# A change to a kernel

A Trainium2 kernel in Tile. Each change is traced through the code before it is run; then its result is given, and at the end why.

## The inputs

From the reference program:

~~~python
D_MODEL = 1024
BATCH = 1
SEQ = 512
DEPTH = 2
GRID_W = 64
PLE_DIM = 256
N_EVEN = (DEPTH + 1) // 2
N_ODD = DEPTH // 2
EPS = 1e-6
RWKV_HEADS = 8
RWKV_HEAD_DIM = 64
RWKV_WIDTH = RWKV_HEADS * RWKV_HEAD_DIM
DECAY_RANK = 64
ICLR_RANK = 64
GATE_RANK = 128
RWKV_SHIFT_COLS = 3 * RWKV_WIDTH + DECAY_RANK + ICLR_RANK
RWKV_COLS = RWKV_SHIFT_COLS + GATE_RANK
RWKV_GN_EPS = 64e-5
HYENA_WIDTH = D_MODEL - RWKV_WIDTH
HYENA_COLS = 3 * HYENA_WIDTH
SHORT_CONV = 3
FILTER_EMB = 17
FILTER_HIDDEN = 64
DECAY_MIN = math.log(1e-2) / 1.5
DECAY_MAX = math.log(1e-2) / 0.3
IN_COLS = RWKV_COLS + HYENA_COLS
NA_HEADS = 16
NA_HEAD_DIM = D_MODEL // NA_HEADS
NA_WIN_ROWS_MAX = 8
NA_WIN_COLS = 16
D_FF = 2816
FFN_CONV = 3
HEAD_DIM = 64
MIX_WIDTH = D_MODEL
N_HEADS_DIL = (MIX_WIDTH // 2) // HEAD_DIM
DIL_CONFIGS = ((128, 1), (512, 4), (2048, 16))
N_HEADS_MLA = (MIX_WIDTH // 2) // HEAD_DIM
MLA_NOPE = HEAD_DIM
MLA_ROPE = HEAD_DIM // 2
MLA_V = HEAD_DIM
Q_LORA = D_MODEL // 4
def setup_inputs(seed=0):
    out = dict(first_inputs(seed))
    for name, value in second_inputs(seed + 1).items():
        if name != "x":
            out[name + "_2"] = value
    return out
def setup_inputs(seed=0):
    import zlib
    import numpy as np
    out = dict(_drawn_inputs(seed))
    spreads = {}
    factors = {'rwkv_w_up': 4.985,
     'rwkv_a0': 4.795,
     'rwkv_k_k': 8.0,
     'rwkv_k_a': 8.0,
     'rwkv_ln_w': 8.0,
     'rwkv_ln_b': 8.0,
     'hy_f_freq': 3.183,
     'na_norm': 8.0,
     'na_q_g': 8.0,
     'na_k_g': 8.0,
     'na_rpb': 6.662,
     'ffn_norm': 3.646,
     'ffn_conv_b': 3.58,
     'ple_norm': 8.0,
     'b_mod_2': 4.707,
     'g_norm_mix_2': 8.0,
     'g_q_dil_2': 8.0,
     'g_k_dil_2': 8.0,
     'g_cq_2': 8.0,
     'w_q_up_2': 3.897,
     'g_ckv_2': 8.0,
     'g_q_nope_2': 23.927,
     'g_q_rope_2': 28.118,
     'g_k_nope_2': 28.326,
     'g_k_rope_2': 26.398,
     'g_norm_mlp_2': 7.566}
    for name, (base, spread) in spreads.items():
        noise = np.random.default_rng([zlib.crc32(name.encode()), seed]).standard_normal(out[name].shape)
        drawn = base * np.exp(spread * noise) if base else spread * noise
        out[name] = jnp.asarray(drawn.astype(out[name].dtype))
    for name, factor in factors.items():
        out[name] = (out[name] * factor).astype(out[name].dtype)
    return out
~~~

## The kernel

This version passes the check below. Parts that the changes do not touch are left out, as marked.

~~~python
import math
from contextlib import ExitStack, contextmanager
import numpy as np
import concourse.bass as bass
import concourse.tile as tile
from concourse import mybir
F32 = mybir.dt.float32
F32R = mybir.dt.float32r
I32 = mybir.dt.int32
AF = mybir.ActivationFunctionType
ALU = mybir.AluOpType
AX = mybir.AxisListType
PSUM = bass.MemoryType.PSUM
P = 128
D = 1024
S = 512
NKD = D // P
DFF = 2816
EPS = 1e-6
# ... lines 20 to 24 left out
        self.cols, self.at = [], {}
# ... lines 26 to 28 left out
        self.at[name] = len(self.cols)
# ... lines 30 to 32 left out
def layout(inp):
# ... lines 34 to 49 left out
    out["na_qk"] = tiles_of(w[:, : 2 * D])
    out["na_v"] = np.ascontiguousarray(
        w[:, 2 * D :].reshape(NKD, P, 2, 512).transpose(2, 0, 1, 3).reshape(16, P, 1, 512)
# ... lines 53 to 55 left out
    vec.add("na_qg", np.tile(a["na_q_g"][0], 2))
    vec.add("na_kg", np.tile(a["na_k_g"][0], 2))
    out["rpb"] = np.ascontiguousarray(np.pad(a["na_rpb"][0].transpose(0, 2, 1), ((0, 0), (8, 8), (0, 0))))
    mask = []
    for c0, k0, n in ((0, 0, 24), (16, 8, 32), (48, 40, 24)):
# ... lines 61 to 63 left out
        mask.append(np.repeat(np.repeat(np.where(ok, 0, -1e30), 8, 0), 8, 1))
# ... lines 65 to 67 left out
    for i in range(2):
# ... lines 69 to 77 left out
        out[f"in_r{i}"] = np.ascontiguousarray(
            np.concatenate([rope, rope[:, sw]], axis=1).reshape(NKD, P, 64).transpose(1, 0, 2)[None]
        )
        out[f"in_v{i}"] = np.ascontiguousarray(w[:, 1024:1536].reshape(NKD, P, 1, 512))
        u = a["w_q_up_2"][i].reshape(256, 8, 96)
        out[f"q_up{i}"] = tiles_of(
# ... lines 84 to 86 left out
        out[f"kn_up{i}"] = tiles_of(np.ascontiguousarray(u[..., :64].reshape(P, 512)))
# ... lines 88 to 96 left out
        vec.add(f"gqr{i}", np.tile(g, 4))
        vec.add(f"gqs{i}", np.tile(g[sw], 4))
# ... lines 99 to 108 left out
    rows = [([2 * j + (p >= 64) for p in range(P)], 64) for j in range(8)]
    rows += [([16] * P, 256), ([17] * P, 128), ([18 if p < 64 else -1 for p in range(P)], 32)]
    rows += [([16 + 4 * j + p // 32 for p in range(P)], 32) for j in range(2)]
    sel = np.zeros((P, len(rows), 32), np.float32)
    cast = np.zeros((64, len(rows), P), np.float32)
    for j, (r, cnt) in enumerate(rows):
# ... lines 115 to 122 left out
    return out, vec.at
def mix_layout(a, out, vec):
# ... lines 125 to 148 left out
    for d, (inc, exc, mid) in enumerate(((i <= j, i < j, i < 32), (i >= j, i > j, i >= 32))):
        for c in (slice(0, 64), slice(64, P)):
# ... lines 151 to 158 left out
    lev.append([m.T for m in lev[0]])
# ... lines 160 to 168 left out
    out["hy_feats"] = np.ascontiguousarray(np.concatenate([t, np.cos(ang64), -np.sin(ang64)], 1).T.astype(f32))
    lo, hi = math.log(1e-2) / 1.5, math.log(1e-2) / 0.3
    deltas = np.abs(np.linspace(lo, hi, 512, dtype=f32))
    decay = np.exp((-t * deltas).astype(np.float64)).astype(f32)
    out["hy_decay"] = np.ascontiguousarray(decay.reshape(4, P, 512).transpose(1, 0, 2))
    n, f = np.arange(S)[:, None], np.arange(S)[None, :]
    th = 2 * math.pi * ((n * f) % (2 * S)) / (2 * S)
    fc, fs = np.cos(th), -np.sin(th)
    fs[:, 0] = (-1.0) ** np.arange(S)
    out["dft_c"], out["dft_s"] = tiles_of(fc.astype(f32)), tiles_of(fs.astype(f32))
# ... lines 179 to 184 stand in the diff
        self.bg = []
        pool = lambda name, **k: ctx.enter_context(tc.tile_pool(name=name, bufs=1, **k))
        self.const = pool("const")
        self.wp = pool("wp")
        self.xp = pool("xp")
        self.dram = pool("dram", space=bass.MemoryType.DRAM)
        nc = self.nc
        self.vecs = self.const.tile([P, ins["vecs"].shape[1]], F32, name="vecs")
# ... lines 193 to 197 left out
        self.weng = nc.gpsimd
# ... lines 199 to 201 left out
    def make_x(self):
        pool = self.ctx.enter_context(self.tc.tile_pool(name="x", bufs=1, side="right"))
        self.x = [pool.tile([P, S], F32, name=f"xr{k}") for k in range(NKD)]
    def load(self):
        self.make_x()
        for k in range(NKD):
            self.nc.scalar.dma_start(self.x[k], self.ins["xT"][:, k])
    def v(self, name, i=0):
        c = self.at[name] + i
        return self.vecs[:, c : c + 1]
# ... lines 212 to 214 left out
    def tmp(self):
        return self.xp.tile([P, S], F32, name="tmp", bufs=3)
    @contextmanager
    def banks(self, **n):
        with self.tc.tile_pool(name="ps", bufs=1, space=PSUM) as self.ps:
            self.nb = n
            yield
    def psum(self, kind="g"):
        return self.ps.tile([P, S], F32, name=f"ps_{kind}", tag=f"ps_{kind}", bufs=self.nb[kind])
    def tick(self, n=1):
        for _ in range(n):
            for g in list(self.bg):
                if next(g, self) is self:
                    self.bg.remove(g)
    def split_weights(self, wd, m, k0, k1):
        nc = self.nc
        n = k1 - k0
        shape = [P, n, wd.shape[3]]
        raw = self.wp.tile(shape, F32, name="raw", tag="raw", bufs=3)
        nc.sync.dma_start(raw, wd[m, :, k0:k1])
        h = self.wp.tile(shape, F32R, name="wh", tag="wh", bufs=self.nw)
        l = self.wp.tile(shape, F32R, name="wl", tag="wl", bufs=self.nw)
        nc.scalar.activation(h, raw, AF.Copy)
        self.weng.tensor_sub(l, raw, h.bitcast(F32))
        return h, l
    def split(self, h, l, src, eng=None):
        nc = self.nc
        nc.scalar.activation(h, src, AF.Copy)
        (eng or nc.vector).tensor_sub(l, src, h.bitcast(F32))
    def mm3(self, out, wh, wl, xh, xl, first, last):
        nc = self.nc
        nc.tensor.matmul(out, wh, xh, start=first, stop=False)
        nc.tensor.matmul(out, wh, xl, start=False, stop=False)
        nc.tensor.matmul(out, wl, xh, start=False, stop=last)
    def gemm(self, wd, ms, xs, evac, k0=0, k1=None, lead=0, tick=1):
        k1 = wd.shape[2] if k1 is None else k1
        ms = list(ms)
        groups = ([ms[:lead]] if lead else []) + [[m] for m in ms[lead:]]
        for g in groups:
            pss = [self.psum() for m in g]
            for c in range(k0, k1, 4):
                n = min(4, k1 - c)
                ws = [self.split_weights(wd, m, c, c + n) for m in g]
                for i in range(n):
                    k = c - k0 + i
                    xh, xl = xs[k]
                    for (h, l), o in zip(ws, pss):
                        self.mm3(o[: wd.shape[3]], h[:, i], l[:, i], xh, xl, k == 0, k == k1 - k0 - 1)
            for m, o in zip(g, pss):
                evac(m, o)
                self.tick(tick)
    def rsqrt(self, out, v, scale, eps, pool, tag, ty=None, op=ALU.add):
        nc = self.nc
        t, y = ty or [pool.tile(list(out.shape), F32, name=f"rs_{c}{tag}", bufs=2) for c in "ty"]
        nc.vector.tensor_scalar(t, v, scale, eps, ALU.mult, op)
        nc.scalar.activation(y, t, AF.Abs_reciprocal_sqrt)
        nc.vector.scalar_tensor_tensor(t, t, -0.5, y, ALU.mult, ALU.mult)
        nc.vector.tensor_mul(t, t, y)
        nc.vector.scalar_tensor_tensor(out, t, 1.5, y, ALU.add, ALU.mult)
# ... lines 274 to 277 left out
    def rms(self, perm=False):
        nc = self.nc
        acc = None
        for k in range(NKD):
            acc = self.add_square(acc, self.xv(k, perm), perm)
        return self.rms_of(acc)
    def add_square(self, acc, x, perm=False):
        nc = self.nc
        sq = self.tmp()
        nc.scalar.activation(self.tv(sq, perm), x, AF.Square)
        if acc is not None:
            nc.gpsimd.tensor_add(sq, sq, acc)
        return sq
    def rms_of(self, acc):
        nc = self.nc
        o = self.psum("a")
# ... lines 294 to 296 left out
        self.rsqrt(rc, o[:, : S // P], 1.0 / D, EPS, self.xp, "n")
        o = self.psum("a")
        for j in range(S // P):
            nc.tensor.matmul(o[:, j * P : (j + 1) * P], rc[:, j : j + 1].to_broadcast([P, P]), self.ident, start=True, stop=True)
        r = self.xp.tile([P, S], F32, name="R", tag="R", bufs=1)
        nc.scalar.activation(r, o, AF.Copy)
        return r, rc
    def scaled_parts(self, g, perm=False):
        nc = self.nc
        return [self.scaled_part(g, k, self.xv(k, perm), perm) for k in range(NKD)]
    def scaled_part(self, g, k, x, perm=False):
# ... lines 308 to 310 left out
        nc.scalar.activation(hv, x, AF.Copy, scale=self.v(g, k))
        nc.vector.scalar_tensor_tensor(lv, x, self.v(g, k), hv.bitcast(F32), ALU.mult, ALU.subtract)
        return h, l
    def ffn(self, i):
# ... lines 315 to 317 left out
        xs = self.scaled_parts(f"ffn_norm{i}")
        R, _ = self.rms()
        with tc.tile_pool(name=f"ffn{i}", bufs=1) as pool:
            def conv(o, m):
                u = pool.tile([P, S], F32, name="u", bufs=3)
                nc.vector.tensor_mul(u, o, R)
# ... lines 324 to 345 left out
    def ple(self, i):
        nc, tc = self.nc, self.tc
        with tc.tile_pool(name=f"ple{i}", bufs=1) as pool:
# ... lines 349 to 353 left out
            xs = self.scaled_parts(f"ple_norm{i}")
            R, _ = self.rms()
# ... lines 356 to 368 left out
    def mod(self):
# ... lines 370 to 376 left out
        self.mpool = self.bgctx.enter_context(self.tc.tile_pool(name="mod", bufs=1))
        self.bg.append(self.mod_steps(act))
        self.edges()
    def mod_steps(self, act):
# ... lines 381 to 383 left out
        def load(n):
            if n < len(steps):
                i, c, k = steps[n]
                ws.append(self.mpool.tile([P, D], F32, name="wmod", tag="wmod", bufs=3))
# ... lines 388 to 415 left out
    def modulated_parts(self, i, c):
        nc = self.nc
        R, _ = self.rms()
        xs = []
# ... lines 420 to 429 left out
    def mlp(self, i):
        nc, tc = self.nc, self.tc
        xs = self.modulated_parts(i, 1)
# ... lines 433 to 449 left out
    def mix(self):
        nc, tc = self.nc, self.tc
        with ExitStack() as ctx:
# ... lines 453 to 460 left out
            xs, acc = [], None
# ... lines 462 to 468 left out
            R, _ = self.rms_of(acc)
            z = {}
            def take(m, o):
                t = zp.tile([P, S + 2], F32, name="z", tag="z", bufs=6)
                nc.gpsimd.memset(t[:, :1], 0.0)
                nc.gpsimd.memset(t[:, S + 1 :], 0.0)
                nc.vector.tensor_mul(t[:, 1 : S + 1], o, R)
                z[m] = t
# ... lines 477 to 490 left out
            rp = ctx.enter_context(tc.tile_pool(name="rwkv", bufs=1, side="right"))
            self.rw_states(rp, c)
            pp = ctx.enter_context(tc.tile_pool(name="rwprep", bufs=1, side="right"))
# ... lines 494 to 505 left out
            fill, prev = filler(), None
            for g in range(8):
# ... lines 508 to 519 left out
                if g == 7:
# ... lines 521 to 523 left out
                    fill = filler2()
# ... lines 525 to 549 left out
    def rw_setup(self, mp):
        nc, ins = self.nc, self.ins
# ... lines 552 to 571 left out
        raw = self.tmp().rearrange("p (a b c) -> p a b c", a=2, b=2)
# ... lines 573 to 606 left out
        gate = [self.xp.tile([P, S], F32R, name="tmp", bufs=3) for i in range(2)]
# ... lines 608 to 613 left out
    def rw_norms(self, mp, c, z):
        nc = self.nc
        ss = self.psum("a")
# ... lines 617 to 621 left out
        c.rs = self.small_rsqrt(ss, mp, "kk", 64.0, 1e-24, ALU.max)
# ... lines 623 to 626 left out
    def rw_prep(self, rp, pp, c, z, p, d):
        nc, ins = self.nc, self.ins
        LOGW = -math.exp(-0.5)
        new = lambda dt=F32: pp.tile([P, S], dt, name="pt", tag="pt", bufs=7)
        raw = pp.tile([P, 2, P], F32, name="upraw", bufs=1)
# ... lines 632 to 643 left out
        sg = new()
        v4 = lambda t: t.rearrange("p (a b) -> p a b", a=4)
        nc.vector.tensor_add(v4(sg), v4(o), w0[:, None, :].to_broadcast([P, 4, P]))
        nc.scalar.activation(sg, sg, AF.Tanh, scale=0.5)
# ... lines 648 to 660 left out
        last, first = (63, 0) if d == 0 else (0, 63)
# ... lines 662 to 665 left out
        nxt, cur = (slice(1, 8), slice(0, 7)) if d == 0 else (slice(0, 7), slice(1, 8))
# ... lines 667 to 677 left out
        nc.scalar.activation(k, a, AF.Identity, scale=c.ka[:, 1, p : p + 1], bias=c.ka[:, 0, p : p + 1])
# ... lines 679 to 710 left out
    def rw_invert(self, rp, c, d, g):
        nc = self.nc
        KR, BK, v = g["KR"], g["BK"], g["v"]
        new = lambda n, b: rp.tile([P, 4, 2, 64], F32, name=n, bufs=b)
# ... lines 715 to 809 left out
    def rw_chain(self, rp, c, g):
# ... lines 811 to 815 left out
        order = range(8) if d == 0 else range(7, -1, -1)
# ... lines 817 to 857 left out
    def rw_out(self, c, p, g, out=None):
# ... lines 859 to 863 left out
        sq, t, gate = self.tmp(), self.tmp(), self.tmp()
# ... lines 865 to 867 left out
        nc.tensor.matmul(o, c.blocks, sq, start=True, stop=True)
# ... lines 869 to 879 left out
    def hy_filter(self, pool):
        nc, ins = self.nc, self.ins
# ... lines 882 to 901 left out
        raw = pool.tile([P, 2], F32, name="altraw")
# ... lines 903 to 905 left out
        for j in range(4):
# ... lines 907 to 909 left out
            for d in range(2):
# ... lines 911 to 914 left out
                sq = pool.tile([P, S], F32, name="sq", bufs=4)
# ... lines 916 to 933 left out
        self.rsqrt(self.hy_n, o[:, :4], 1.0, EPS, pool, "h")
        self.spec = self.dram.tile([2, 4, P, S], F32, name="spec")
        ny = self.psum("c")
# ... lines 937 to 939 left out
        yield
        def store(part, m, o):
            t = pool.tile([P, S], F32, name="pm", bufs=3)
            nc.scalar.activation(t, o, AF.Copy)
            if part == 1 and m == 0:
                nc.scalar.activation(t[:1], ny[:1], AF.Copy)
            nc.gpsimd.dma_start(self.spec[part, m], t)
        for part, wd, parts in ((0, ins["dft_c"], plus), (1, ins["dft_s"], minus)):
            for m in range(4):
                self.gemm(wd, [m], parts, lambda m, o: store(part, m, o), tick=0)
                yield
    def hy_conv(self, pool, xs, R):
        nc = self.nc
        c = {}
        def evac(m, o):
            u = self.tmp()
            nc.vector.tensor_mul(u, o, R)
            part, i = divmod(m, 4)
# ... lines 958 to 964 left out
        for m in range(4):
            for p in (1, 2, 0):
                self.gemm(self.ins["hy_in"], [m + 4 * p], xs, evac)
                yield
    def conv3(self, c, u, w, b, m):
        nc = self.nc
        nc.scalar.activation(c, u, AF.Identity, scale=self.v(f"{w}w1", m), bias=self.v(b, m))
        nc.vector.scalar_tensor_tensor(c[:, 1:], u[:, : S - 1], self.v(f"{w}w0", m), c[:, 1:], ALU.mult, ALU.add)
        nc.vector.scalar_tensor_tensor(c[:, : S - 1], u[:, 1:], self.v(f"{w}w2", m), c[:, : S - 1], ALU.mult, ALU.add)
    def hy_long(self, pool, pp):
# ... lines 975 to 978 left out
        for c in range(4):
            s = t2()
            nc.gpsimd.dma_start(s, self.spill[c])
            o = self.psum()
            for j in range(4):
                nc.tensor.transpose(o[:, j * P : (j + 1) * P], s[:, j * P : (j + 1) * P], self.ident)
            for j in range(4):
                t = slice(c * P, (c + 1) * P)
                self.split(st[j][0][:, t], st[j][1][:, t], o[:, j * P : (j + 1) * P])
        yield
        spec = [self.pair(k) for k in range(NKD)]
        held = {}
        def product(m, i, o):
            t = t2()
            nc.scalar.activation(t, o, AF.Copy)
# ... lines 994 to 997 left out
            kr, ki = self.tmp(), self.tmp()
# ... lines 999 to 1011 left out
            for k, t in ((m, re), (4 + m, a)):
                self.split(*spec[k], t)
        for m in range(4):
            self.gemm(self.ins["dft_c"], [m], st, lambda _, o: product(m, 0, o))
            self.gemm(self.ins["dft_s"], [m], st, lambda _, o: product(m, 1, o))
            yield
        yt = [pt().bitcast(F32) for j in range(4)]
        for m in range(4):
            self.gemm(self.ins["idft"], [m], spec, lambda m, o: nc.scalar.activation(yt[m], o, AF.Copy))
            yield
        outs = []
        for c in range(4):
# ... lines 1024 to 1026 left out
            o = self.psum()
# ... lines 1028 to 1033 left out
            self.split(h, l, s)
            outs.append((h, l))
            if "yb" in self.dbg:
                nc.sync.dma_start(self.dbg["yb"][:, c], s)
        yield outs
    def edges(self):
# ... lines 1040 to 1043 left out
        self.bg.append(self.edge_steps(self.mpool))
    def edge_steps(self, pool):
# ... lines 1046 to 1048 left out
        yield
        for h0 in range(0, 16, 4):
            mst = pool.tile([P, 4, 256], F32, name="mst")
            for i in range(16):
# ... lines 1053 to 1056 left out
                if i % 4 == 3:
                    yield
            nc.scalar.activation(mst, mst, AF.Copy, scale=8.0)
            for h in range(4):
                b = pool.tile([P, 640], F32, name="nb", tag="nb", bufs=2)
# ... lines 1062 to 1064 left out
                yield
    def na(self):
        nc, tc = self.nc, self.tc
        with ExitStack() as ctx:
            pool = ctx.enter_context(tc.tile_pool(name="na", bufs=1))
            raw, rs, sums = {}, {}, {}
            new = lambda: pool.tile([P, S], F32, name="raw", tag="raw", bufs=18)
            vh = [pool.tile([P, D], F32R, name=f"vh{j}") for j in range(4)]
            vl = [pool.tile([P, D], F32R, name=f"vl{j}") for j in range(4)]
            def value(j, o, c):
# ... lines 1075 to 1115 stand in the diff
                nc.vector.tensor_add(x, x, self.tv(o, True))
            es = [[pool.tile([P, P * len(t[4])], F32, name=f"e{b}{j}") for j, t in enumerate(self.TQ)] for b in range(2)]
# ... lines 1118 to 1143 stand in the diff
        nc = self.nc
        bias = pool.tile([P, 640], F32, name="bias", bufs=2)
        nc.sync.dma_start(bias, self.nbias[h])
        qs, kh, kl = self.stacked(q, k, h, pool)
        pth = pool.tile([P, 10, P], F32R, name="pth", bufs=2)
        ptl = pool.tile([P, 10, P], F32R, name="ptl", bufs=2)
        for j, (k0, n, o0, b0, kts) in enumerate(self.TQ):
            o = self.psum("s")
            q = qs[:, j * P : (j + 1) * P]
            nc.tensor.matmul(o[:, :n], q, kh[:, k0 : k0 + n], start=True, stop=False)
# ... lines 1154 to 1160 stand in the diff
            nk = len(kts)
            for t in range(nk):
                nc.tensor.transpose(o[:, t * P : (t + 1) * P], e[:, t * P : (t + 1) * P], self.ident)
            o = o[:, : nk * P].rearrange("p (t c) -> p t c", c=P)
            b = (0, 1, 4, 7)[j]
            b = slice(b, b + 2 * nk - 1, 2)
            nc.scalar.activation(pth[:, b], o, AF.Copy)
            nc.vector.tensor_sub(ptl[:, b], o, pth[:, b].bitcast(F32))
        o = self.psum("o")[:64]
        c = slice(64 * h, 64 * h + 64)
        parts = ((1, 0, 3, 2), (2, 3, 4, 7), (2, 1, 3, 5), (0, 0, 2, 0), (3, 2, 4, 8))
        for i, (k, j0, j1, b) in enumerate(parts):
# ... lines 1173 to 1184 stand in the diff
        nc.sync.dma_start(kh[r2].bitcast(F32), kh[r].bitcast(F32))
        nc.gpsimd.tensor_sub(kl[r], k, kh[r].bitcast(F32))
        nc.sync.dma_start(kl[r2].bitcast(F32), kl[r].bitcast(F32))
# ... lines 1188 to 1200 stand in the diff
        nc = self.nc
        c = self.const
        self.sel = c.tile(list(self.ins["sel"].shape), F32, name="sel")
        nc.sync.dma_start(self.sel, self.ins["sel"])
        self.cast = c.tile(list(self.ins["cast"].shape), F32R, name="cast")
        n = self.cast.shape[1]
        with self.tc.tile_pool(name="setup1", bufs=1) as pool:
            raw = pool.tile([64, n, P], F32, name="castraw")
            nc.sync.dma_start(raw, self.ins["cast"])
            nc.scalar.activation(self.cast, raw, AF.Copy)
    def setup2(self):
        nc = self.nc
        c = self.const2 = self.ctx.enter_context(self.tc.tile_pool(name="const2", bufs=1))
        self.cos = c.tile([P, S], F32, name="cos")
        self.sin = c.tile([P, S], F32, name="sin")
# ... lines 1216 to 1221 left out
        self.bg.append(self.bias_steps(bp, dist, ln))
    def bias_steps(self, pool, dist, ln):
        nc = self.nc
        pi = pool.tile([P, S], I32, name="pi")
        nc.sync.dma_start(pi, self.ins["pos"].to_broadcast([P, S]))
# ... lines 1227 to 1229 left out
        for n, src in (("k", pi), ("q", qi)):
            hi, lo = [pool.tile(list(src.shape), F32, name=f"{n}{i}") for i in range(2)]
            t = pool.tile(list(src.shape), I32, name="ti", bufs=2)
            nc.vector.tensor_scalar(t, src, 12, None, ALU.arith_shift_right)
            nc.vector.tensor_copy(hi, t)
            nc.vector.tensor_scalar(hi, hi, 4096.0, None, ALU.mult)
            t = pool.tile(list(src.shape), I32, name="ti", bufs=2)
            nc.vector.tensor_scalar(t, src, 4095, None, ALU.bitwise_and)
            nc.vector.tensor_copy(lo, t)
            parts += [hi, lo]
            yield
        khi, klo, qhi, qlo = parts
        for j in range(4):
            t = self.tmp()
# ... lines 1244 to 1246 left out
            yield
# ... lines 1248 to 1251 left out
        yield
        nc.scalar.activation(self.sin, ang, AF.Sin, scale=self.v("rope_sign"))
# ... lines 1254 to 1257 left out
        nc.scalar.activation(self.cos, ang, AF.Sin)
        yield
        for h in range(8):
            for j in range(4):
                b = pool.tile([P, S], F32, name="b", tag="b", bufs=2)
                nc.scalar.activation(b, dist[:, j], AF.Copy, scale=-8.0 * 2.0 ** -(h + 1))
                nc.gpsimd.tensor_add(b, b, ln[:, 384 - P * j :][:, :S])
                nc.sync.dma_start(self.dbias[h, j], b)
                yield
    def reduce_turns(self, ang, pool, shape):
        nc = self.nc
        n = pool.tile(shape, F32, name="turns", bufs=2)
        big = 12582912.0
        nc.vector.tensor_scalar(n, ang, 1 / (2 * math.pi), big, ALU.mult, ALU.add)
        nc.vector.tensor_scalar(n, n, -big, None, ALU.add)
        rest = 2 * math.pi
        for bits in (5, 13, 21, None):
            part = rest if bits is None else math.floor(rest * 2.0**bits) / 2.0**bits
            rest -= part
            nc.vector.scalar_tensor_tensor(ang, n, -part, ang, ALU.mult, ALU.add)
        nc.vector.tensor_scalar(ang, ang, 3.1415925, -3.1415925, ALU.min, ALU.max)
# ... lines 1279 to 1288 stand in the diff
        return rs
    def cast_rows(self, rs, j, kind="a"):
        o = self.psum(kind)
        self.nc.tensor.matmul(o, self.cast[:, j], rs, start=True, stop=True)
        return o
    def by_token(self, wd, xs, put):
        nk = len(xs)
        for js in ([[j] for j in range(4)] if nk == 1 else [range(4)]):
            pss = [self.psum() for _ in js]
            for k in range(nk):
                if k or not js[0]:
                    wh, wl = self.split_weights(wd, k, 0, 1)
                xh, xl = xs[k]
                for j, o in zip(js, pss):
                    t = slice(j * P, (j + 1) * P)
                    self.mm3(o, xh[:, t], xl[:, t], wh[:, 0], wl[:, 0], k == 0, k == nk - 1)
            for j, o in zip(js, pss):
                put(j, o)
                self.tick()
    def values(self, wd, xs, pool):
        vs = []
        def put(j, o):
            h = pool.tile([P, S], F32R, name="vh", tag="vh", bufs=8)
            l = pool.tile([P, S], F32R, name="vl", tag="vl", bufs=8)
            self.split(h, l, o)
            vs.append((h, l))
        self.by_token(wd, xs, put)
        return vs
    def head(self, scores, scale, vs, col, pool, put):
        nc = self.nc
        out = self.psum("o")[:64]
        for half in range(2):
            pth = pool.tile([P, 2, 4, P], F32R, name="pth", bufs=2)
            ptl = pool.tile([P, 2, 4, P], F32R, name="ptl", bufs=2)
            for jj in range(2):
                s, mx = scores(2 * half + jj)
                e = pool.tile([P, S], F32, name="e", bufs=3)
                self.probabilities(e, s, mx, scale, pool, nc.scalar if jj else nc.vector)
                o = self.psum("t")
                for k in range(4):
                    nc.tensor.transpose(o[:, k * P : (k + 1) * P], e[:, k * P : (k + 1) * P], self.ident)
                nc.scalar.activation(pth[:, jj], o, AF.Copy)
                nc.vector.tensor_sub(ptl[:, jj], o, pth[:, jj].bitcast(F32))
            w = slice(half * 256, half * 256 + 256)
            for k, (vh, vl) in enumerate(vs):
                v = slice(col, col + 64)
                self.mm3(out[:, w], vh[:, v], vl[:, v], pth[:, :, k], ptl[:, :, k], k == 0, k == 3)
        put(out)
    def attn(self, i):
        nc, tc = self.nc, self.tc
        with ExitStack() as ctx:
            pool = ctx.enter_context(tc.tile_pool(name=f"attn{i}", bufs=1))
# ... lines 1341 to 1353 stand in the diff
                ss = self.psum("a")
                self.gemm(self.ins[f"in_f{i}"], range(3), xs, lambda m, o: take(m, o, pat[m], ss, m == 0), lead=3)
                self.gemm(self.ins[f"in_r{i}"], [0], xs, lambda m, o: take("r", o, 10, ss, rows=64))
                self.gemm(self.ins[f"in_f{i}"], range(3, 11), xs, lambda m, o: take(m, o, pat[m], ss, False, m == 10))
                rs = self.small_rsqrt(ss, pool, "A")
                vs = self.values(self.ins[f"in_v{i}"], xs, pool)
                def normed(name, j, g, k):
                    h, l = self.pair(k)
                    o = self.cast_rows(rs, j)
                    t = raw.pop(name)
                    nc.vector.scalar_tensor_tensor(t, t, g, o, ALU.mult, ALU.mult)
                    self.split(h, l, t, nc.gpsimd)
                    return h, l
                cq = [normed(m, 8, self.v(f"gcq{i}", m), 5 + m) for m in range(2)]
                ckv = [normed(2, 9, self.v(f"gckv{i}"), 7)]
            ctx.enter_context(self.banks(g=2, a=1, s=2, t=2, o=1))
            outs = {k: self.pair(k) for k in range(4)}
            def put(h, o):
                oh, ol = outs[h // 2]
                r = slice(64 * (h % 2), 64 * (h % 2) + 64)
                nc.scalar.activation(oh[r], o, AF.Copy)
                nc.vector.tensor_sub(ol[r], o, oh[r].bitcast(F32))
            mla = {}
            def prepare():
                ss = self.psum("a")
# ... lines 1379 to 1409 stand in the diff
                for _ in range(2):
                    next(fill, None)
            for _ in fill:
                pass
# ... lines 1414 to 1431 stand in the diff
            g = self.v(f"gkr{i}")
            nc.vector.scalar_tensor_tensor(t[:32], kr[:32], g[:32], self.cos[:32], ALU.mult, ALU.mult)
            nc.vector.scalar_tensor_tensor(t[32:64], kr[32:64], g[32:64], self.sin[32:64], ALU.mult, ALU.mult)
            krot = self.tmp()[:32]
            nc.vector.tensor_add(krot, t[:32], t[32:64])
# ... lines 1437 to 1476 stand in the diff
                self.gemm(self.ins[f"out2{i}"], [h], first, add, 0, 4)
            self.gemm(self.ins[f"out2{i}"], range(NKD), [outs[k] for k in range(4, NKD)], add, 4, NKD)
    def store(self):
        for k in range(NKD):
            self.nc.sync.dma_start(self.out[:, k], self.x[k])
STAGES = "mix mod ffn.0 ple.0 drain na setup2 ffn.1 drain ple.1 attn.0 mlp.0 attn.1 mlp.1".split()
def body(ctx, tc, ins, at, out, stages=None, dbg=None):
    net = Net(ctx, tc, ins, at, out)
    net.dbg = dbg or {}
    for s in stages or STAGES:
        name, *args = s.split(".")
# ... lines 1488 to 1490 left out
def kernel(**inputs):
    import concourse.bacc as bacc
    from concourse.bass_utils import run_bass_kernel_spmd
    arrays, at = layout(inputs)
    nc = bacc.Bacc("TRN2", target_bir_lowering=False, num_devices=1)
    ins = {
        n: nc.dram_tensor(f"in_{n}", v.shape, mybir.dt.from_np(v.dtype), kind="ExternalInput").ap()
        for n, v in arrays.items()
    }
    out = nc.dram_tensor("out_xT", (P, NKD, S), F32, kind="ExternalOutput").ap()
    with tile.TileContext(nc, schedule_with_timeline_sim=True) as tc, ExitStack() as ctx:
        body(ctx, tc, ins, at, out)
# ... lines 1503 to 1505 left out
~~~

## The check

Each version is built for the chip and then run in the instruction-level simulator with its race detector on. The run must end, and the outputs must be finite and agree with the reference within bounds. A version can fail by a data race, a semaphore race, a deadlock, NaN or inf, wrong values, a read of memory that it has not written, or a refusal by the build. The simulator fills memory that was never written with NaN and refuses most reads of bytes that still belong to an earlier tile. Tile gives a tile its slot at its first write; tiles of one tag take their slots in the order in which the code first writes them, while other ready work may be reordered; a deadlock over slots is found when the kernel is built.

## Change 1, to the kernel above

~~~diff
--- before.py
+++ after.py
@@ -179,6 +179,7 @@
     wt = np.where(np.arange(S) == 0, 1.0, 2.0)[:, None] / (2 * S)
     out["idft"] = tiles_of(np.concatenate([wt * fc.T, wt * fs.T], 0).astype(f32))
     out["alt"] = np.tile(((-1.0) ** np.arange(P)).astype(f32)[:, None], (1, 2))
+HD = 10
 class Net:
     def __init__(self, ctx, tc, ins, at, out):
         self.tc, self.nc, self.ins, self.at, self.out = tc, tc.nc, ins, at, out
@@ -1075,41 +1076,51 @@
                 h, l = vh[j][:, c], vl[j][:, c]
                 nc.scalar.activation(h, o, AF.Copy, scale=rc[:, j : j + 1])
                 nc.vector.scalar_tensor_tensor(l, o, rc[:, j : j + 1], h.bitcast(F32), ALU.mult, ALU.subtract)
+            order = lambda b: [m + w for m in range(4 * b, 4 * b + 4) for w in (0, 8)]
+            def take(m, o):
+                w, p = divmod(m, 8)
+                b, j = p // 4, 4 * w + p % 4
+                if j == 0:
+                    sums[b] = self.psum("a")
+                t = new()
+                nc.vector.tensor_mul(t, o, R)
+                raw[m] = t
+                sq = self.tmp()
+                nc.scalar.activation(sq, t, AF.Square)
+                self.head_sums(sums[b], j, sq, j == 0, j == 7)
+                if j == 7:
+                    rs[b] = self.small_rsqrt(sums[b], pool, f"{b}")
             with self.banks(g=5, a=3):
                 xs = self.scaled_parts("na_norm", True)
                 R, rc = self.rms(True)
-                def take(m, o):
-                    w, h = divmod(m, 8)
-                    if h == 0:
-                        sums[w] = self.psum("a")
-                    t = new()
-                    nc.vector.tensor_mul(t, o, R)
-                    raw[m] = t
-                    sq = self.tmp()
-                    nc.scalar.activation(sq, t, AF.Square)
-                    self.head_sums(sums[w], h, sq, h == 0, h == 7)
-                    if h == 7:
-                        rs[w] = self.small_rsqrt(sums[w], pool, f"{w}")
-                self.gemm(self.ins["na_qk"], [m + w for m in range(8) for w in (0, 8)], xs, take, lead=4)
-                self.by_token(self.ins["na_v"][:8], xs, lambda j, o: value(j, o, slice(0, 512)))
+                self.gemm(self.ins["na_qk"], order(0), xs, take, lead=4)
             ctx.enter_context(self.banks(g=2, a=1, s=2, t=2, o=1))
+            def values(q):
+                pss = [self.psum() for _ in range(2)]
+                at = [o[:, c : c + 256] for o in pss for c in (0, 256)]
+                wd = self.ins["na_v"][8 * (q // 2) : 8 * (q // 2) + 8, :, :, 256 * (q % 2) : 256 * (q % 2) + 256]
+                for k in range(NKD):
+                    wh, wl = self.split_weights(wd, k, 0, 1)
+                    xh, xl = xs[k]
+                    for j, o in enumerate(at):
+                        t = slice(j * P, (j + 1) * P)
+                        for i, (a, b) in enumerate(((xh, wh), (xl, wh), (xh, wl))):
+                            nc.tensor.matmul(
+                                o, a[:, t], b[:, 0], start=k + i + j % 2 == 0,
+                                stop=k == NKD - 1 and i == 2 and j % 2 == 1,
+                            )
+                    if k % 2 and k < NKD - 1:
+                        yield
+                for j, o in enumerate(at):
+                    value(j, o, slice(256 * q, 256 * q + 256))
+                yield
             def rest():
-                for q in (2, 3):
-                    pss = [self.psum() for _ in range(2)]
-                    at = [o[:, c : c + 256] for o in pss for c in (0, 256)]
-                    for k in range(NKD):
-                        wh, wl = self.split_weights(self.ins["na_v"][8 * (q // 2) + k :, :, :, 256 * (q % 2) :][:, :, :, :256], 0, 0, 1)
-                        for j, o in enumerate(at):
-                            t = slice(j * P, (j + 1) * P)
-                            xh, xl = xs[k]
-                            for i, (a, b) in enumerate(((xh, wh), (xl, wh), (xh, wl))):
-                                nc.tensor.matmul(
-                                    o, a[:, t], b[:, 0], start=k + i + j % 2 == 0, stop=k == NKD - 1 and i == 2 and j % 2 == 1
-                                )
-                        if k % 2:
-                            yield
-                    for j, o in enumerate(at):
-                        value(j, o, slice(256 * q, 256 * q + 256))
+                yield from values(1)
+                for m in order(1):
+                    self.gemm(self.ins["na_qk"], [m], xs, take)
+                    yield
+                yield from values(2)
+                yield from values(3)
             outs = []
             def add(m, o):
                 x = self.xv(m, True)
@@ -1118,26 +1129,28 @@
             for e2 in es:
                 for e in e2:
                     nc.gpsimd.memset(e, 0.0)
+            for _ in values(0):
+                pass
             fill = rest()
-            self.weng = nc.vector
             for h in range(16):
-                m, r = h // 2, slice(64 * (h % 2), 64 * (h % 2) + 64)
-                if h % 2 == 0:
-                    outs.append([new().bitcast(F32R) for _ in range(2)])
-                    for name, w, g in ((m, 0, "na_qg"), (8 + m, 1, "na_kg")):
-                        o = self.cast_rows(rs[w], m)
-                        nc.vector.scalar_tensor_tensor(raw[name], raw[name], self.v(g), o, ALU.mult, ALU.mult)
-                o = self.na_head(h, raw[m], raw[8 + m], vh, vl, es[h % 2], pool)
-                oh, ol = outs[m]
-                nc.scalar.activation(oh[r], o, AF.Copy)
-                nc.vector.tensor_sub(ol[r], o, oh[r].bitcast(F32))
+                with tc.high_priority(offset=2000):
+                    m, r = h // 2, slice(64 * (h % 2), 64 * (h % 2) + 64)
+                    if h % 2 == 0:
+                        outs.append([new().bitcast(F32R) for _ in range(2)])
+                        for name, j, g in ((m, m % 4, "na_qg"), (8 + m, 4 + m % 4, "na_kg")):
+                            o = self.cast_rows(rs[m // 4], j, "s")
+                            nc.vector.scalar_tensor_tensor(raw[name], raw[name], self.v(g), o, ALU.mult, ALU.mult)
+                    o = self.na_head(h, raw[m], raw[8 + m], vh, vl, es[h % 2], pool)
+                    oh, ol = outs[m]
+                    nc.scalar.activation(oh[r], o, AF.Copy)
+                    nc.vector.tensor_sub(ol[r], o, oh[r].bitcast(F32))
                 if h < 8:
-                    next(fill, None)
+                    for _ in range(2):
+                        next(fill)
                 else:
                     for _ in fill:
                         pass
                     self.gemm(self.ins["na_out"], [h - 8], outs[:4], add, 0, 4)
-            self.weng = nc.gpsimd
             self.gemm(self.ins["na_out"], range(NKD), outs[4:], add, 4, NKD)
     TQ = [(0, 192, 0, 64, (0, 1)), (64, 256, 192, 0, (0, 1, 2)), (192, 256, 192, 0, (1, 2, 3)), (320, 192, 448, 0, (2, 3))]
     def na_head(self, h, q, k, vh, vl, es, pool):
@@ -1154,7 +1167,7 @@
             nc.tensor.matmul(o[:, :n], q, kl[:, k0 : k0 + n], start=False, stop=True)
             e = es[j]
             ev = e[:, k0 - P * kts[0] :][:, :n]
-            mx = pool.tile([P, 1], F32, name="mx", bufs=6)
+            mx = pool.tile([P, 1], F32, name="mx", bufs=8)
             nc.vector.tensor_tensor_reduce(ev, o[:, :n], bias[:, o0 : o0 + n], 1.0, -3e38, ALU.add, ALU.max, mx)
             self.probabilities(ev, ev, mx, 0.125, pool, nc.scalar if j % 2 else nc.vector)
             o = self.psum("t")
@@ -1173,12 +1186,12 @@
             b = slice(b, b + j1 - j0)
             self.mm3(o[:, j0 * P : j1 * P], vh[k][:, c], vl[k][:, c], pth[:, b], ptl[:, b], i == 0, i == 4)
         return o
-    def stacked(self, q, k, h, pool):
+    def stacked(self, q, k, h, pool, bufs=6):
         nc = self.nc
         r = slice(64 * (h % 2), 64 * (h % 2) + 64)
         r2 = slice(64, P) if h % 2 == 0 else slice(0, 64)
         q, k = q[r], k[r]
-        qs, kh, kl = [pool.tile([P, S], F32R, name="hd", tag="hd", bufs=6) for _ in range(3)]
+        qs, kh, kl = [pool.tile([P, S], F32R, name="hd", tag="hd", bufs=bufs) for _ in range(3)]
         nc.scalar.activation(qs[r], q, AF.Copy)
         nc.gpsimd.tensor_sub(qs[r2], q, qs[r].bitcast(F32))
         nc.scalar.activation(kh[r], k, AF.Copy)
@@ -1188,13 +1201,15 @@
         return qs, kh, kl
     def probabilities(self, e, s, mx, scale, pool, eng):
         nc = self.nc
-        nb = pool.tile([P, 1], F32, name="nb", bufs=6)
+        nb = pool.tile([P, 1], F32, name="nb", bufs=8)
         nc.vector.tensor_scalar(nb, mx, -scale, None, ALU.mult)
-        sm = pool.tile([P, 1], F32, name="sm", bufs=6)
+        sm = pool.tile([P, 1], F32, name="sm", bufs=8)
         nc.scalar.activation(e, s, AF.Exp, scale=scale, bias=nb, accum_out=sm)
         nc.vector.reciprocal(sm, sm)
         if eng is nc.scalar:
             nc.scalar.activation(e, e, AF.Copy, scale=sm)
+        elif eng is nc.gpsimd:
+            eng.tensor_mul(e, e, sm.to_broadcast(list(e.shape)))
         else:
             eng.tensor_scalar(e, e, sm, None, ALU.mult)
     def setup1(self):
@@ -1279,10 +1294,19 @@
     def head_sums(self, o, j, sq, first, last):
         k = sq.shape[0]
         self.nc.tensor.matmul(o[:32], self.sel[:k, j], sq, start=first, stop=last)
-    def small_rsqrt(self, o, pool, tag, scale=1.0, eps=EPS, op=ALU.add):
+    def small_rsqrt(self, o, pool, tag, scale=1.0, eps=EPS, op=ALU.add, eng=None):
         nc = self.nc
         t, y = self.tmp()[:32], self.tmp()[:32]
-        self.rsqrt(y, o[:32], scale, eps, pool, "s", (t, y), op)
+        if eng is None:
+            self.rsqrt(y, o[:32], scale, eps, pool, "s", (t, y), op)
+        else:
+            n = self.tmp()[:32]
+            nc.vector.tensor_scalar(t, o[:32], scale, eps, ALU.mult, op)
+            nc.scalar.activation(y, t, AF.Abs_reciprocal_sqrt)
+            eng.tensor_mul(t, t, y)
+            eng.tensor_mul(n, t, y)
+            eng.tensor_scalar(n, n, -0.5, 1.5, ALU.mult, ALU.add)
+            eng.tensor_mul(y, y, n)
         rs = pool.tile([64, S], F32R, name=f"rs{tag}")
         nc.scalar.activation(rs[:32], y, AF.Copy)
         nc.vector.tensor_sub(rs[32:], y, rs[:32].bitcast(F32))
@@ -1341,13 +1365,16 @@
             raw = {}
             new = lambda: pool.tile([P, S], F32, name="raw", tag="raw", bufs=16)
             pat = {0: 8, 1: 8, 2: 9} | {3 + m: m for m in range(8)}
-            def take(name, o, j=None, sums=None, first=False, last=False, rows=P):
+            def take(name, o, j=None, sums=None, first=False, last=False, rows=P, late=False):
                 t = new()
                 nc.scalar.activation(t[:rows], o[:rows], AF.Copy)
                 raw[name] = t
                 if j is not None:
                     sq = self.tmp()
-                    nc.scalar.activation(sq[:rows], o[:rows], AF.Square)
+                    if late:
+                        nc.gpsimd.tensor_mul(sq, t, t)
+                    else:
+                        nc.scalar.activation(sq[:rows], o[:rows], AF.Square)
                     self.head_sums(sums, j, sq[:rows], first, last)
             with self.banks(g=6, a=2):
                 xs = self.modulated_parts(i, 0)
@@ -1379,31 +1406,36 @@
                 pat = {m: m for m in range(4)} | {4: 11, 5: 12}
                 for m in range(8):
                     self.gemm(
-                        self.ins[f"q_up{i}"], [m], cq, lambda m, o: take(f"q{m}", o, pat.get(m), ss, m == 0)
+                        self.ins[f"q_up{i}"], [m], cq, lambda m, o: take(f"q{m}", o, pat.get(m), ss, m == 0, late=True)
                     )
                     yield
                 for m in range(4):
                     self.gemm(
-                        self.ins[f"kn_up{i}"], [m], ckv, lambda m, o: take(f"k{m}", o, 4 + m, ss, False, m == 3)
+                        self.ins[f"kn_up{i}"], [m], ckv, lambda m, o: take(f"k{m}", o, 4 + m, ss, False, m == 3, late=True)
                     )
                     yield
-                mla["rs"] = self.small_rsqrt(ss, pool, "B")
+                mla["rs"] = self.small_rsqrt(ss, pool, "B", eng=nc.gpsimd)
                 mla["vs"] = self.values(self.ins[f"v_up{i}"], ckv, pool)
-            fill = prepare()
-            for h in range(8):
-                m, r = h // 2, slice(64 * (h % 2), 64 * (h % 2) + 64)
+            def ready(h):
+                m = h // 2
                 if h % 2 == 0:
                     for name, j, g in ((3 + m, m, "gq"), (7 + m, 4 + m, "gk")):
-                        o = self.cast_rows(rs, j, "s")
+                        o = self.cast_rows(rs, j, "g")
                         nc.vector.scalar_tensor_tensor(raw[name], raw[name], self.v(f"{g}{i}"), o, ALU.mult, ALU.mult)
-                qs, kh, kl = self.stacked(raw[3 + m], raw[7 + m], h, pool)
+                return self.stacked(raw[3 + m], raw[7 + m], h, pool, HD)
+            fill = prepare()
+            nxt = ready(0)
+            for h in range(8):
+                qs, kh, kl = nxt
+                if h < 7:
+                    nxt = ready(h + 1)
                 def scores(j):
                     b = pool.tile([P, S], F32, name="b", bufs=3)
                     nc.sync.dma_start(b, self.dbias[h, j])
                     o = self.psum("s")
                     nc.tensor.matmul(o, qs[:, j * P : (j + 1) * P], kh, start=True, stop=False)
                     nc.tensor.matmul(o, qs[:, j * P : (j + 1) * P], kl, start=False, stop=True)
-                    mx = pool.tile([P, 1], F32, name="mx", bufs=6)
+                    mx = pool.tile([P, 1], F32, name="mx", bufs=8)
                     nc.vector.tensor_tensor_reduce(b, o, b, 1.0, -3e38, ALU.add, ALU.max, mx)
                     return b, mx
                 self.head(scores, 0.125, vs, 64 * h, pool, lambda o: put(h, o))
@@ -1414,18 +1446,18 @@
             rsb, vs = mla["rs"], mla["vs"]
             outs.update({k: self.pair(k) for k in range(4, NKD)})
             cg, sg = new(), new()
-            nc.vector.tensor_scalar(cg, self.cos, self.v(f"gqr{i}"), None, ALU.mult)
-            nc.vector.tensor_scalar(sg, self.sin, self.v(f"gqs{i}"), None, ALU.mult)
+            nc.scalar.activation(cg, self.cos, AF.Copy, scale=self.v(f"gqr{i}"))
+            nc.scalar.activation(sg, self.sin, AF.Copy, scale=self.v(f"gqs{i}"))
             rot = []
             for j in range(2):
                 x1, x2 = raw.pop(f"q{4 + j}"), raw.pop(f"q{6 + j}")
-                nc.vector.tensor_mul(x1, x1, cg)
+                nc.gpsimd.tensor_mul(x1, x1, cg)
                 nc.gpsimd.tensor_mul(x2, x2, sg)
                 nc.gpsimd.tensor_add(x1, x1, x2)
                 o = self.cast_rows(rsb, 11 + j)
                 nc.vector.tensor_mul(x1, x1, o)
                 xh, xl = x2.bitcast(F32R), new().bitcast(F32R)
-                self.split(xh, xl, x1)
+                self.split(xh, xl, x1, nc.gpsimd)
                 rot.append((xh, xl))
             kr = raw.pop("r")
             t = self.tmp()
@@ -1437,40 +1469,46 @@
             o = self.cast_rows(rs, 10)
             nc.vector.tensor_mul(krot, krot, o[:32])
             own, shared, rows = (slice(0, 64), slice(64, P)), (slice(64, 96), slice(0, 32)), (slice(0, 96), slice(0, P))
-            keys = [[pool.tile([P, S], F32R, name=f"key{b}{j}") for j in range(2)] for b in range(2)]
+            keys = [[pool.tile([P, S], F32R, name="hd", tag="hd", bufs=HD) for j in range(2)] for b in range(2)]
             for b in range(2):
                 nc.scalar.activation(keys[b][0][shared[b]], krot, AF.Copy)
                 nc.vector.tensor_sub(keys[b][1][shared[b]], krot, keys[b][0][shared[b]].bitcast(F32))
                 if b:
                     for t in keys[b]:
-                        nc.vector.memset(t[32:64].bitcast(F32), 0.0)
+                        nc.gpsimd.memset(t[32:64].bitcast(F32), 0.0)
             def add(m, o):
                 nc.vector.scalar_tensor_tensor(
                     self.x[m], o, self.mods[i][:, 2, m : m + 1], self.x[m], ALU.mult, ALU.add
                 )
-            first = [outs[k] for k in range(4)]
-            for h in range(8):
+            def prepared(h):
                 m, b = h // 2, h % 2
                 r, r2 = own[b], shared[b]
                 if b == 0:
                     for name, g, j in ((f"q{m}", "gqn", m), (f"k{m}", "gkn", 4 + m)):
-                        o = self.cast_rows(rsb, j)
+                        o = self.cast_rows(rsb, j, "a")
                         nc.vector.scalar_tensor_tensor(raw[name], raw[name], self.v(f"{g}{i}"), o, ALU.mult, ALU.mult)
-                query = [pool.tile([P, S], F32R, name="hd", tag="hd", bufs=6) for _ in range(2)]
+                query = [pool.tile([P, S], F32R, name="hd", tag="hd", bufs=HD) for _ in range(2)]
                 key = keys[b]
                 for t, name in ((query, f"q{m}"), (key, f"k{m}")):
                     nc.scalar.activation(t[0][r], raw[name][r], AF.Copy)
                     nc.gpsimd.tensor_sub(t[1][r], raw[name][r], t[0][r].bitcast(F32))
                 for t, src in zip(query, rot[h // 4]):
-                    nc.sync.dma_start(t[r2].bitcast(F32), src[32 * (h % 4) : 32 * (h % 4) + 32].bitcast(F32))
+                    src = src[32 * (h % 4) : 32 * (h % 4) + 32]
+                    nc.sync.dma_start(t[r2].bitcast(F32), src.bitcast(F32))
                     if b:
                         nc.gpsimd.memset(t[32:64].bitcast(F32), 0.0)
-                qh, ql, kh, kl = [t[rows[b]] for t in query + key]
+                return [t[rows[b]] for t in query + key]
+            first = [outs[k] for k in range(4)]
+            nxt = prepared(0)
+            for h in range(8):
+                qh, ql, kh, kl = nxt
+                if h < 7:
+                    nxt = prepared(h + 1)
                 def scores(j):
                     o = self.psum("s")
                     t = slice(j * P, (j + 1) * P)
                     self.mm3(o, qh[:, t], ql[:, t], kh, kl, True, True)
-                    mx = pool.tile([P, 1], F32, name="mx", bufs=6)
+                    mx = pool.tile([P, 1], F32, name="mx", bufs=8)
                     nc.vector.tensor_reduce(mx, o, AX.X, ALU.max)
                     return o, mx
                 self.head(scores, 96.0**-0.5, vs, 64 * h, pool, lambda o: put(8 + h, o))
~~~

### Trace

1. Diff, in order.
   - `HD = 10` is a module constant.
   - In `na`, `take` moves out of the bank block. `sums`/`rs` are keyed by group of four pairs, and only `order(0)` runs in the first bank set.
   - `values(q)` becomes a generator of 256 value columns. `rest` yields v1, eight QK gemms, v2 and v3.
   - Heads sit under `tc.high_priority`, casts use PSUM kind "s", and `weng` stays gpsimd.
   - `mx`, `nb` and `sm` go from 6 to 8 slots, and `stacked` takes `bufs`.
   - `probabilities` gets a gpsimd arm. `small_rsqrt` gets an `eng` arm with a third `tmp`.
   - `attn`: late squares run on gpsimd, `ready`/`prepared` run one head ahead, `keys` move to tag "hd", and several ops change engine.

2. Do the group sums start and stop correctly? `order(0)` is 0,8,1,9,2,10,3,11. For m=0, w=0,p=0 gives b=0,j=0: `sums[0]` is made with start. For m=8, j=4. For m=3, j=3. For m=11, w=1,p=3 gives j=7: stop and `rs[0]`. `order(1)` gives m=4 j=0, m=12 j=4 and finally m=15 j=7, making `rs[1]`. Rows 2j and 2j+1 therefore hold query pair m%4 at j=m%4 and key pair at 4+m%4. The reader uses `cast_rows(rs[m // 4], j, "s")` with those same two indices. Group indexing agrees.

3. Are values and raws written before the head that reads them? `rest` has 4 yields for v1 (k=1,3,5 and the end), 8 for gemms, 4 for v2 and 4 for v3: 20 in all. Heads 0 to 7 call `next` 16 times, so no StopIteration.
   - Calls 1-4 (h=0,1) finish v1, columns 256-511, first read at head 4. `values(0)` gave columns 0-255 before the loop.
   - Calls 5-12 (h=2..5) produce raw 4,12,...,7,15 and `rs[1]`, first read at h=8.
   - Calls 13-16 (h=6,7) finish v2, columns 512-767, read from head 8. The writes precede the fourth yield.
   - v3 drains at h=8 and head 12 is its first reader.

   Every read follows its write in program order, and Tile derives dependencies from that order.

4. Do the value matmuls accumulate correctly? Two [P,512] fp32 banks hold four 256-column halves. `start=k + i + j % 2 == 0` fires only for even j at k=0,i=0. The Trainium skill's PSUM page says such a start clears bits over the whole bank × quadrants, so odd j overwrites first and then adds. j=0 issues before j=1, and no later start hits the bank. The old `rest` carried the same flags, but what closes it is the bit rule. The slice `8*(q//2)`, `256*(q%2)` for q=1 gives rows 0-7, columns 256-511, with `wd.shape[3]` = 256 matching `b[:, 0]`.

5. PSUM slots in `na`. 2+1+2+2+1 = 8 banks. `values` holds both "g" tiles across yields; does a head need "g"? `na_head` uses s, t and o, and the cast uses s. QK gemms start only after v1 evacuates. `sums[1]` holds the single "a" from h=2 to h=5; the casts no longer touch "a", so no cycle arises.

6. Does "raw" with 18 slots still suffice? At h=2 there are outs 4, raws 1-3 with keys 6, and two new. At h=6: outs 8, pair 3 is 2, pairs 4-7 are 8, total 18. At h=8: outs 10 plus 8 raws = 18. At h=10: 12 + 6 = 18. Releases come from earlier heads. Would slot rotation matter, since outs0 outlives later tiles? Slots come from a free pool. The passing `attn` also shows it: tile "r" is fourth of 28 in a 16-slot tag and is read only after all of `prepare`. Out-of-order release is supported.

7. Can high priority break an order? Head instructions may move ahead of fill work, but data dependencies and first-write order per tag remain. In tag "raw", outs2 precedes raw6 in code, and outs2 depends only on head 4, which needs v1 and `rs[0]`, both earlier. No head tile waits on fill that is placed after it. `tmp` is not used by `na_head`. The `offset` keyword itself is not defined in the printed lines.

8. R, rc and xs are read during the loop. R is an `xp` tile with one slot, and no other `rms` is called in `na` before the last `take`, so it keeps its bytes. Stage "drain" precedes `na`, and the ticks in gemm find no printed background work.

9. `small_rsqrt` with gpsimd: t=ty, n=ty·y, n=1.5-0.5n, y=y·n is the same Newton step. It reads PSUM only through `nc.vector.tensor_scalar`; the gpsimd ops touch SBUF tiles, as the PSUM page requires. Three `tmp` tiles are live in three slots. The earlier `sq` is released by its matmul, on which the read of `ss` depends anyway, and no printed tmp is held across the step.

10. Late squares: `tensor_mul(sq, t, t)` covers all 128 rows. Every late call has default rows=P, with t fully written by the copy. The operands are SBUF.

11. Dilated heads: `ready(h+1)` comes before head h, three "hd" tiles each, six live of ten. Its casts use "g". `prepare` holds "a" for `ss`, while its gemms take one "g" at a time and evacuate it. Raw count: 9 + 12 produced by h=5 minus pairs 0-2 (6) = 15, under 16. Later r + 12 + cg + sg + one xl = 16; the second xl reuses the slot of the first freed x1.

12. MLA: keys 4 plus two query pairs = 8 of 10; head 7's three tiles are released by then. Space: former hd 6 + key 4 = 10 tiles, now 10, no growth; only a few [P,1] slots are added. Does `prepared(h+1)` overwrite keys in use? It writes `keys[(h+1)%2]`, while head h reads `keys[h%2]`. Head h-1 read the target earlier in program order, a tracked WAR. For b=1, rows 0:32 come from krot, 32:64 from memset, 64:128 per head. Query rows match, DMA and memset included. For b=0 rows 0:96 are all written. `qh..kl` are bound before `nxt` is replaced and used at once by `head`. Casts use "a", free after rsB was formed.

13. Moved ops: cg and sg use ScalarE Copy with a per-partition scale, a form already in `scaled_part`. x1·cg and the split subtraction on gpsimd use SBUF only. x1 times PSUM `o` stays on vector. The gpsimd arm of `probabilities` is never selected.

14. Weighing: no fault emerged. The riskiest new access is the lookahead write into shared `keys` and the two-slot/one-slot PSUM kinds; both close on the alternation `keys[b]` and on the kinds "s", "g", "a" chosen for the casts. Remaining doubt lies in the priority call and slot pressure. A pass is expected.

Verdict before the run: it passes the check (chance of passing: 82 in 100).

### Result

The version passed the check.

## Why change 1 passed

A near version read memory that it had not written, or went out of bounds:

~~~text
RuntimeError: Attempt to read data for sbuf tensor vh1_10407 (id: 1737) accessed memory that's potentially conflicting with
  - wmod_9968 (line 388, 
~~~

From that version to this one:

~~~diff
--- before.py
+++ after.py
@@ -1110,8 +1110,9 @@
                                 stop=k == NKD - 1 and i == 2 and j % 2 == 1,
                             )
-                    if k % 2:
+                    if k % 2 and k < NKD - 1:
                         yield
                 for j, o in enumerate(at):
                     value(j, o, slice(256 * q, 256 * q + 256))
+                yield
             def rest():
                 yield from values(1)
~~~

`values` must copy its PSUM sums into `vh`/`vl` before the yield that ends its share of calls. In this version `if k % 2 and k < NKD - 1` yields at k=1,3,5, and the last `yield` comes after the `value(...)` loop. `rest` has 4+8+4+4 = 20 yields. Heads 0 to 7 make 16 calls, so calls 13 to 16 run `values(2)` through its evacuation and columns 512 to 767 are written. Head 8 reads columns 512 to 575 before `for _ in fill` runs, because that drain stands after `na_head`.

The near version also yields four times per quarter, but at k=1,3,5,7, with the evacuation after the fourth. Call 5 still evacuates quarter 1 at head 2, early enough for head 4. Call 16 stops at k=7 of quarter 2, before `value`, so head 8 reads unwritten columns. The message names `vh1` against an older `wmod` tile. That fits the first entry of `parts`, `(1, 0, 3, 2)`, which reads `vh[1]` first. That head 8 is the reader is likely, since the message prints no head.

The deciding rule is from the code and the stated check: Tile can order a read only after a write that the program has already issued, and the simulator refuses most reads of bytes that still belong to an earlier tile.

The trace in hindsight. The forecast was right. Step 3 decided it: it counted 20 yields and 16 calls, placed quarter 2 in calls 13 to 16, and noted "The writes precede the fourth yield". Recounted, all of that holds. Step 14 ranked the `keys` lookahead and the one- and two-slot PSUM kinds as the riskiest points and left out the value evacuation, although the near version broke there. Step 7 rested on the unprinted meaning of `offset`, and step 8 on left-out lines for "drain" and the background steps. The pass settles, for this build and simulator run, the doubts about the priority call and slot pressure. It settles nothing about the chip.

To carry over. When a generator interleaved with a fixed number of `next` calls produces data, count the calls up to each reader and check that the producing write stands before the last yield reached, not merely that the yield total matches.
